# A change to a kernel

A Trainium2 kernel in raw Bass. Each change is traced through the code before it is run; then its result is given, and at the end why.

## The inputs

From the reference program:

~~~python
D_MODEL = 1024
BATCH = 1
SEQ = 256
DEPTH = 1
N_MIXERS = 2
N_ATTN_LAYERS = (DEPTH + N_MIXERS - 1) // N_MIXERS
N_FOURIER_LAYERS = DEPTH // N_MIXERS
N_DIFF_HEADS = 8
DIFF_HEAD_DIM = D_MODEL // N_DIFF_HEADS // 2
DIFF_V_DIM = 2 * DIFF_HEAD_DIM
Q_BLOCK = 128
N_FOURIER_GROUPS = 4
FOURIER_GROUP_DIM = D_MODEL // N_FOURIER_GROUPS
N_EXPERT_GROUPS = 4
EXPERTS_PER_GROUP = 4
N_EXPERTS = N_EXPERT_GROUPS * EXPERTS_PER_GROUP
EXPERT_TOP_K = 2
D_EXPERT = D_MODEL // 2
N_ADA = 6
ADA_INIT_SCALE = 0.5
EPS = 1e-6
N_ATTN_HEADS = 8
ATTN_HEAD_DIM = 64
KV_LATENT = 256
N_IDX_HEADS = 8
IDX_HEAD_DIM = 32
TOPK_MAX = 256
N_RWKV_HEADS = 8
RWKV_HEAD_DIM = 64
DECAY_LORA = 64
AAA_LORA = 64
GATE_LORA = 160
N_GROUPS = 4
EXPERTS_PER_GROUP_2 = 8
N_EXPERTS_2 = N_GROUPS * EXPERTS_PER_GROUP_2
D_EXPERT_2 = 512
TOP_K_EXPERTS = 2
NORM_EPS = 1e-6
GN_EPS = 64e-5
ATTN_W = N_ATTN_HEADS * ATTN_HEAD_DIM
RWKV_W = N_RWKV_HEADS * RWKV_HEAD_DIM
IDX_Q_W = N_IDX_HEADS * IDX_HEAD_DIM
def setup_inputs(seed=0):
    out = dict(first_inputs(seed))
    for name, value in second_inputs(seed + 1).items():
        if name != "x":
            out[name + "_2"] = value
    return out
def setup_inputs(seed=0):
    import zlib
    import numpy as np
    out = dict(_drawn_inputs(seed))
    spreads = {}
    factors = {'norm_mix': 6.666,
     'norm_ffn': 4.158,
     'attn_lam_q1': 3.155,
     'attn_lam_k1': 102.712,
     'attn_lam_q2': 6.639,
     'attn_lam_k2': 8.0,
     'attn_subln': 4.716,
     'router_group_b': 8.0,
     'router_expert_b': 7.964,
     'mix_norm_g_2': 4.313,
     'kv_norm_g_2': 28.621,
     'q_norm_g_2': 30.375,
     'k_norm_g_2': 32.938,
     'rwkv_w2_2': 5.41,
     'rwkv_a0_2': 7.459,
     'rwkv_k_k_2': 200.0,
     'rwkv_k_a_2': 8.0,
     'rwkv_ln_w_2': 200.0,
     'rwkv_ln_b_2': 197.439,
     'moe_norm_g_2': 14.388,
     'router_expert_bias_2': 32.474,
     'rwkv_w0_2': 2.686}
    for name, (base, spread) in spreads.items():
        noise = np.random.default_rng([zlib.crc32(name.encode()), seed]).standard_normal(out[name].shape)
        drawn = base * np.exp(spread * noise) if base else spread * noise
        out[name] = __import__('jax').numpy.asarray(drawn.astype(out[name].dtype))
    for name, factor in factors.items():
        out[name] = (out[name] * factor).astype(out[name].dtype)
    return out
~~~

## The kernel

This version passes the check below. Parts that the changes do not touch are left out, as marked.

~~~python
import math
from contextlib import ExitStack
import numpy as np
import concourse.bass as bass
from concourse import mybir
F32 = mybir.dt.float32
I32 = mybir.dt.int32
ALU = mybir.AluOpType
ACT = mybir.ActivationFunctionType
X = mybir.AxisListType.X
P = 128
S = 256
D = 1024
NT = S // P
KC = D // P
EPS = 1e-6
CELL = 4096
SLOTS = 64
ROUNDS = S // SLOTS
FE = 512
FC = FE // P
# ... lines 22 to 32 left out
def build(nc, inp, out, debug=None, until=99):
    ctx = ExitStack()
    with ctx:
# ... lines 36 to 38 left out
        def sem(name):
            if name not in sems:
                sems[name] = nc.alloc_semaphore(name)
            return sems[name]
# ... lines 43 to 59 left out
        v_step = chain(nc.vector, "v_chain")
        p_step = chain(nc.gpsimd, "p_chain")
        ring = sb("ring", 6 * CELL)
        side = sb("side", 2 * CELL)
        acc = sb("acc", 6 * D)
        tmp = sb("tmp", CELL)
        x_sb = sb("x_sb", NT * D)
        xn_sb = sb("xn_sb", NT * D)
        hT_sb = sb("hT_sb", KC * S)
        gate_rows = sb("gate_rows", 2 * D)
        ident = sb("ident", P)
        ones = sb("ones", P)
        before = sb("before", P)
        headones = sb("headones", P)
        slot_ids = sb("slot_ids", SLOTS)
# ... lines 75 to 78 left out
        modc = sb("modc", 4 * KC)
# ... lines 80 to 85 left out
        rounds_i = sb("rounds_i", 1, I32)
# ... lines 87 to 90 left out
        x3 = x_sb[:, :].rearrange("p (t d) -> p t d", t=NT)
        xn3 = xn_sb[:, :].rearrange("p (t d) -> p t d", t=NT)
        hT = hT_sb[:, :].rearrange("p (c s) -> p c s", c=KC)
        g_b = gate_rows[:, :].rearrange("p (g d) -> p g d", g=2)
# ... lines 95 to 213 left out
        def ada_columns(pe, vecs, bank, name, chunks=None, perm=False):
# ... lines 215 to 237 left out
        def load_sqrt(act, col):
            act.activation(small[:, 16 + col:17 + col], ones[:, 0:1], ACT.Sqrt)
        def rms_scalar(act, n, scr, ready):
            for t in range(NT):
                act.wait_ge(sem(ready[0]), ready[1 + t])
                act.activation(scr[:, t * D:(t + 1) * D], x3[:, t, :], ACT.Square,
                               accum_out=small[:, 8 + t:9 + t]).then_inc(sem("ssq"), 1)
            act.wait_ge(sem("ms_done"), n + 1)
            act.activation(small[:, 12:14], small[:, 10:12], ACT.Sqrt).then_inc(sem("root"), 1)
# ... lines 247 to 288 left out
        def hT_wait(eng, n, c=KC - 1):
# ... lines 290 to 332 left out
        def load_expert(sp, k, cells):
            for i in cells:
                sp.dma_start(ring[:, i * CELL:(i + 1) * CELL], MOE[k][i % 3][i // 3:i // 3 + 1, :, :].rearrange(
                    "o (p c) n -> p (o c n)", p=P)).then_inc(
                    sem(f"moe{k}_loaded{i}"), 16)
# ... lines 338 to 374 left out
                               pattern=[[-1, P]], channel_multiplier=1).then_inc(sem("ident"), 1)
# ... lines 376 to 387 left out
            pe.wait_ge(sem("ident"), 1)
# ... lines 389 to 699 left out
        def load_router(sp, k, wg, we, bg, be):
# ... lines 701 to 705 left out
            if bg is not None:
                sp.dma_start(tmp[:, 2560:2560 + NG], bg.broadcast_to((P, NG))).then_inc(sem(f"router{k}"), 16)
            sp.dma_start(tmp[:, 2560 + NG:2560 + NG + ne], be.broadcast_to((P, ne))).then_inc(sem(f"router{k}"), 16)
        oT = hT
        def residual(v, g, i, name):
# ... lines 711 to 714 left out
            xs = x3[:, t, n * 512:(n + 1) * 512]
            v.tensor_tensor(xs, xs, y, ALU.add).then_inc(sem(name + "_x"), 1)
# ... lines 717 to 765 left out
        def output_scalar(act):
            for step in OT_STEPS:
                if step[0] in OT_SCALAR:
                    act.wait_ge(sem("oT_psum"), OT_STEPS.index(step) + 1)
                    for c in step:
                        act.activation(oT[:, c, :], ps[4 + c // 2][:, (c % 2) * S:(c % 2 + 1) * S], ACT.Copy, scale=sub08).then_inc(
# ... lines 772 to 791 left out
        QROUNDS = S // QSLOTS
        Q_TAB = QROUNDS * NE_MAX + 4
        QUAD_TABLES = [acc[:, i * NT * Q_TAB:(i + 1) * NT * Q_TAB].rearrange("p (t n) -> p t n", t=NT) for i in range(3)]
        GROUP_AT = (4, 0, 2)
        def group(g):
            s_ = g % 4
            return ring[:, GROUP_AT[s_] * CELL:(GROUP_AT[s_] + 2) * CELL] if s_ < 3 else side[:, :]
        def load_group(sp, quad, g):
            j, half = g % 6 // 2, g % 2
# ... lines 801 to 806 stand in the diff
            W_TAB = ROUNDS * ne + 2
            bias = tmp[:, 2560:2560 + NR]
            pos = pos_t[:, 0:NT * W_TAB].rearrange("p (t n) -> p t n", t=NT)
            mask = mask_t[:, 0:NT * W_TAB].rearrange("p (t n) -> p t n", t=NT)
            gate = gate_t[:, 0:NT * W_TAB].rearrange("p (t n) -> p t n", t=NT)
            at = [2600]
            def t2(*dims):
                n = int(np.prod(dims))
                a = tmp[:, at[0]:at[0] + n]
# ... lines 816 to 823 left out
            gm, em, zs, v1, m1, v2, m2, d12, w1, w2, gw = [t2(NT) for _ in range(11)]
            ohg, gs = t2(NT, NG), t2(NT, NG)
            prod = t2(NT, NG, EP)
            esel, e2, oh1, oh2, ew, em_ = [t2(NT, EP) for _ in range(6)]
            cnt, thr, rf = t2(ne), t2(4), t2(4)
            def per(a, n):
                return a.unsqueeze(2).broadcast_to((P, NT, n))
            if True:
                def route_pool(pool):
                    pool.iota(prio, pattern=[[-1, 8]], base=8, channel_multiplier=0,
                              allow_small_or_imprecise_dtypes=True).then_inc(sem("prio"), 1)
                    pool.memset(acc[:, 0:2 * D], 0.0)
                def route_tensor(pe):
                    pe.wait_ge(sem("masked"), k + 1)
                    pe.matmul(ps[1][:, 0:ne], before[:, :], mask[:, 0, 0:ne], start=True, stop=True)
                    pe.matmul(ps[1][:, ne:2 * ne], ones[:, :], mask[:, 0, 0:ne], start=True, stop=False)
                    pe.matmul(ps[1][:, ne:2 * ne], before[:, :], mask[:, 1, 0:ne], start=False, stop=True)
                    pe.matmul(ps[1][:, 2 * ne:3 * ne], ones[:, :], mask[:, 0, 0:ne], start=True, stop=False)
                    pe.matmul(ps[1][:, 2 * ne:3 * ne], ones[:, :], mask[:, 1, 0:ne], start=False, stop=True).then_inc(
# ... lines 843 to 848 left out
                def route_vector(v):
# ... lines 850 to 897 left out
                    for q in range(1, ROUNDS):
                        v.tensor_copy(mask[:, :, q * ne:(q + 1) * ne], mask[:, :, 0:ne])
                        v.tensor_copy(gate[:, :, q * ne:(q + 1) * ne], gate[:, :, 0:ne])
                    if k == 0:
                        gate_add(v, 1, 2)
                    v.wait_ge(sem("places"), k + 1)
                    pp = ps[1][:, 0:NT * ne].rearrange("p (t n) -> p t n", t=NT)
# ... lines 905 to 915 stand in the diff
            pos, mask, gate = QUAD_TABLES
            xg = hT_sb[:, 0:1024].rearrange("p (c n) -> p c n", c=KC)
            outb = hT_sb[:, 1024:2048]
            hid = tmp[:, 0:FE]
            hidT = tmp[:, FE:2 * FE].rearrange("p (f n) -> p f n", f=FC)
            oh = tmp[:, 1024:1280].rearrange("p (t n) -> p t n", t=NT)
            ohw = tmp[:, 1280:1536].rearrange("p (t n) -> p t n", t=NT)
            pT = tmp[:, 1536:1792]
            zero = tmp[:, 1792:1792 + 512]
            y_ps, gate_ps, up_ps, out_ps = ps[0:4], ps[4], ps[5], ps[6:8]
            with nc.Block() as block:
                @block.sync
                def _(sp):
# ... lines 929 to 935 left out
                    rounds = sp.value_load(rounds_i[0:1, 0:1], min_val=1, max_val=QROUNDS)
# ... lines 937 to 945 left out
                def _(pe):
                    rounds = pe.value_load(rounds_i[0:1, 0:1], min_val=1, max_val=QROUNDS)
                    def gather(half):
                        for c in range(4 * half, 4 * half + 4):
                            for t in range(NT):
                                last = pe.matmul((gate_ps, up_ps)[half][:, (c % 4) * P:(c % 4 + 1) * P],
                                                 xn3[:, t, c * P:(c + 1) * P], oh[:, t, :],
                                                 start=(t == 0), stop=(t == NT - 1))
                        last.then_inc(sem("q_gat_psum"), 1)
                    def group_ready(i, g):
                        pe.wait_ge(sem(f"q_loaded{g % 4}"), 48 * i + 16 * (g // 4 + 1))
                    def project(i, g0, bank):
                        for half in range(2):
                            group_ready(i, g0 + half)
                            w = group(g0 + half).rearrange("p (e c n) -> p e c n", e=4, c=4)
                            for c in range(4 * half, 4 * half + 4):
                                for e in range(4):
                                    es = slice(e * QSLOTS, (e + 1) * QSLOTS)
                                    last = pe.matmul(bank[es, :], xg[:, c, es], w[:, e, c % 4, :],
                                                     start=(c == 0), stop=(c == KC - 1))
                            last.then_inc(sem("q_used"), 1)
                    def down(i, g0):
                        for half in range(2):
                            group_ready(i, g0 + half)
                            w = group(g0 + half).rearrange("p (e f n) -> p e f n", e=4, f=2)
                            for h in range(2):
                                for f in range(2 * half, 2 * half + 2):
                                    for e in range(4):
                                        es = slice(e * QSLOTS, (e + 1) * QSLOTS)
                                        last = pe.matmul(out_ps[h][es, :], hidT[:, f, es], w[:, e, f % 2, h * 512:(h + 1) * 512],
                                                         start=(f == 0), stop=(f == FC - 1))
                            last.then_inc(sem("q_used"), 1)
                    def scatter(stop):
                        for t in range(NT):
                            for h in range(2):
                                last = pe.matmul(y_ps[2 * t + h][:, :], pT[:, t * P:(t + 1) * P], outb[:, h * 512:(h + 1) * 512],
                                                 start=False, stop=stop, skip_group_check=True)
                            if stop:
                                last.then_inc(sem("q_y_done"), 1)
# ... lines 985 to 1014 left out
                    pe.wait_ge(sem("q_out0_done"), rounds * NQ + 1)
                    pe.wait_ge(sem("q_out1_done"), rounds * NQ + 1)
                    scatter(True)
                @block.scalar
                def _(act):
                    rounds = act.value_load(rounds_i[0:1, 0:1], min_val=1, max_val=QROUNDS)
                    def take(half, count):
                        act.wait_ge(sem("q_gat_psum"), count)
                        for c in range(4 * half, 4 * half + 4):
                            last = act.activation(xg[:, c, :], (gate_ps, up_ps)[half][:, (c % 4) * P:(c % 4 + 1) * P],
                                                  ACT.Identity, scale=modc[:, 2 * KC + c:2 * KC + c + 1],
                                                  bias=modc[:, 3 * KC + c:3 * KC + c + 1])
                        last.then_inc(sem("q_gat_done"), 1)
# ... lines 1028 to 1037 left out
                def _(v):
                    rounds = v.value_load(rounds_i[0:1, 0:1], min_val=1, max_val=QROUNDS)
# ... lines 1040 to 1069 left out
                    def y_of(g):
                        return tmp[:, 2304 + g * 512:2304 + (g + 1) * 512] if g < 3 else tmp[:, 0:512]
                    for g in range(5):
                        if g < 4:
                            t, h = g // 2, g % 2
                            v.wait_ge(sem("q_y_done"), t + 1)
                            v.tensor_tensor(y_of(g), y_ps[g][:, :], g_b[:, 1, h * 512:(h + 1) * 512], ALU.mult).then_inc(
                                sem("q_gy"), 1)
                        if g:
                            t, h = (g - 1) // 2, (g - 1) % 2
                            v.wait_ge(sem("q_gy"), g)
                            xs = x3[:, t, h * 512:(h + 1) * 512]
                            v.tensor_tensor(xs, xs, y_of(g - 1), ALU.add).then_inc(sem("x_new1"), 1)
        def route_quads():
            k, ne, has_bg = 1, NE_MAX, False
            EP = ne // NG
            NR = NG + ne
            bias = tmp[:, 2560:2560 + NR]
            pos, mask, gate = QUAD_TABLES
# ... lines 1089 to 1100 left out
            gm, em, zs, v1, m1, v2, m2, d12, w1, w2, gw = [t2(NT) for _ in range(11)]
# ... lines 1102 to 1104 left out
            cnt, thr, rf, first_slot = t2(1), t2(QROUNDS), t2(1), t2(QROUNDS)
            def per(a, n):
                return a.unsqueeze(2).broadcast_to((P, NT, n))
            if True:
                def route_pool(pool):
# ... lines 1110 to 1114 left out
                    pool.memset(pos, 0.0).then_inc(sem("prio"), 1)
                    pool.memset(mask, 0.0).then_inc(sem("prio"), 1)
                    pool.memset(gate, 0.0).then_inc(sem("prio"), 1)
                def route_tensor(pe):
# ... lines 1119 to 1123 left out
                    pe.matmul(ps[1][:, 2 * ne:3 * ne], ones[:, :], mask[:, 1, 0:ne], start=False, stop=True).then_inc(
# ... lines 1125 to 1132 left out
                def route_vector(v):
# ... lines 1134 to 1175 left out
                    for t in range(NT):
                        for tab in (mask, gate):
                            v.tensor_copy(tab[:, t, ne:QROUNDS * ne].rearrange("p (q e) -> p q e", q=QROUNDS - 1),
                                          tab[:, t, 0:ne].unsqueeze(1).broadcast_to((P, QROUNDS - 1, ne)))
                    v.wait_ge(sem("places"), k + 1)
                    for t in range(NT):
                        v.tensor_tensor(pos[:, t, 0:QROUNDS * ne].rearrange("p (q e) -> p q e", q=QROUNDS),
                                        ps[1][:, t * ne:(t + 1) * ne].unsqueeze(1).broadcast_to((P, QROUNDS, ne)),
                                        first_slot.unsqueeze(2).broadcast_to((P, QROUNDS, ne)), ALU.subtract)
                    v_step(v.tensor_reduce(cnt, ps[1][:, 2 * ne:3 * ne], X, ALU.max))
                    v_step(v.tensor_tensor(thr, first_slot, cnt.broadcast_to((P, QROUNDS)), ALU.is_lt))
# ... lines 1187 to 1193 stand in the diff
            mask = mask_t[:, 0:NT * W_TAB].rearrange("p (t n) -> p t n", t=NT)
            gate = gate_t[:, 0:NT * W_TAB].rearrange("p (t n) -> p t n", t=NT)
            xg = hT_sb[:, 0:1024].rearrange("p (c n) -> p c n", c=KC)
            outb = hT_sb[:, 1024:2048]
            hid = tmp[:, 0:FE]
            hidT = tmp[:, FE:2 * FE].rearrange("p (f n) -> p f n", f=FC)
# ... lines 1200 to 1206 stand in the diff
            def odd(e, j, par):
                return par == 1 and j == 0 and e in SPARE
            def flat(e, j, par):
                if odd(e, j, par):
                    return side[:, SPARE[e] * CELL:(SPARE[e] + 1) * CELL]
                return ring[:, (3 * e + j) * CELL:(3 * e + j + 1) * CELL]
            def dst(e, j, par):
                if odd(e, j, par):
                    return side[:, SPARE[e] * CELL:(SPARE[e] + 1) * CELL].rearrange("p (c n) -> p c n", c=KC)
                return expert_cell(3 * e + j)
            def loaded(e, j, par):
                return sem(f"moe{n}_odd{e}" if odd(e, j, par) else f"moe{n}_loaded{3 * e + j}")
            def wait_loaded(pe, e, j, i, par):
                own = j == 0 and e in SPARE
                pe.wait_ge(loaded(e, j, par), 16 * i + 16 if own else 32 * i + 16 * par + 16)
            def load_weights(sp, e, j, pair, par):
                w = MOE[k][j][bass.ds(2 * pair + e, 1), :, :].rearrange("o (p c) n -> p (o c n)", p=P)
                sp.dma_start(flat(e, j, par), w).then_inc(loaded(e, j, par), 16)
            def load_spared(sp, pair, it, par):
                if not isinstance(it, int):
                    sp.wait_ge(sem("gate_used" + n), it - 1)
                for e in SPARE:
                    load_weights(sp, e, 0, pair, par)
            def load_rest(sp, pair, it, par):
                for j in range(3):
                    for e in range(2):
# ... lines 1233 to 1417 stand in the diff
                if not isinstance(it, int) or it:
                    eng.wait_ge(sem("ada2_row_used"), it)
                eng.dma_start(ws, inp["ada_w_2"][0][bass.ds(it * P, P), 0:2 * D]).then_inc(sem("ada2_row_loaded"), 16)
            else:
                eng.wait_ge(sem("ada2_row_loaded"), 16 * it + 16)
                eng.scalar_tensor_tensor(a, ws, cond[:, bass.ds(it + KC, 1)], a, ALU.mult, ALU.add).then_inc(
                    sem("ada2_row_used"), 1)
        def after_first(sp, last_pair):
            sp.dma_start(g_b[:, 0, :], inp["norm_final"].rearrange("(a n) -> a n", a=1).broadcast_to((P, D))).then_inc(
                sem("nf_loaded"), 16)
            load_ada2(sp, 0)
# ... lines 1429 to 1440 stand in the diff
                attention_pool(pool)
                output_pool(pool)
                route_pool(pool)
            @block.tensor
            def _(pe):
                start_tensor(pe)
# ... lines 1447 to 1466 stand in the diff
        give_back()
        COUNTED = {
            "pj_psum": ("pj_q", "pj_q", "pj_kv", "pj_qi", "pj_ki"),
# ... lines 1470 to 1486 left out
        MIX_CELLS = 4
# ... lines 1488 to 1492 left out
        def p2_load(sp, i, dst, src):
            sp.dma_start(dst, src).then_inc(sem(f"p2_loaded{i % MIX_CELLS}"), 16)
# ... lines 1495 to 1510 left out
        def shifted_own(act, m):
            n = 32 if m == 14 else P
            act.wait_ge(sem("pj_shift"), m + 1)
            act.activation(mixed[0:n, m, :], ps[SHIFT_BANKS[m]][0:n, 0:S], ACT.Copy, scale=omm[0:n, m:m + 1]).then_inc(
# ... lines 1515 to 1546 left out
        count = [0] * MIX_CELLS
# ... lines 1548 to 1577 left out
        if True:
# ... lines 1579 to 1627 left out
            def project_tensor(pe):
# ... lines 1629 to 1663 left out
                        dots(pe, u)
                    shifted_product(pe, m)
# ... lines 1666 to 1672 stand in the diff
                    act.wait_ge(sem("pj_psum"), at("pj_q", t + 1))
                    act.activation(q_tok[:, t, :], ps[t][:, :], ACT.Copy).then_inc(sem("pj_out"), 1)
                act.wait_ge(sem("pj_psum"), at("pj_kv", 1))
                act.activation(tmp[:, 1024:1536], ps[2][:, :], ACT.Copy).then_inc(sem("pj_out"), 1)
                act.wait_ge(sem("pj_out"), at("pj_q_out", 2))
                act.activation(acc[:, 4096:5120], tmp[:, 0:1024], ACT.Square).then_inc(sem("pj_out"), 1)
# ... lines 1679 to 1687 left out
                act.activation(tmp[:, 1536:2048], ps[3][:, :], ACT.Copy).then_inc(sem("pj_out"), 1)
                act.wait_ge(sem("pj_psum"), at("pj_ki", 1))
                act.activation(kiT, ps[4][:, 0:S], ACT.Copy).then_inc(sem("pj_out"), 1)
                act.activation(w_idx, ps[4][:, S:S + 16], ACT.Copy, scale=1.0 / 16.0).then_inc(sem("pj_out"), 1)
# ... lines 1692 to 2532 left out
            def _(sp):
                project_sync(sp)
                sparse_sync(sp)
                recur_sync(sp)
                scan_sync(sp)
                merge_sync(sp)
            @block.gpsimd
            def _(pool):
                project_pool(pool)
                sparse_pool(pool)
                prepare_pool(pool)
                recur_pool(pool)
                merge_pool(pool)
                quads_pool(pool)
            @block.tensor
            def _(pe):
                project_tensor(pe)
                sparse_tensor(pe)
                prepare_tensor(pe)
                recur_tensor(pe)
                scan_tensor(pe)
                merge_tensor(pe)
                quads_tensor(pe)
            @block.scalar
            def _(act):
                project_scalar(act)
                sparse_scalar(act)
                prepare_scalar(act)
                recur_scalar(act)
                scan_scalar(act)
                merge_scalar(act)
                quads_scalar(act)
            @block.vector
            def _(v):
                project_vector(v)
                sparse_vector(v)
                prepare_vector(v)
                recur_vector(v)
                scan_vector(v)
                merge_vector(v)
                quads_vector(v)
# ... lines 2574 to 2597 left out
~~~

## The check

Each version is built for the chip and then run in the instruction-level simulator with its race detector on. The run must end, and the outputs must be finite and agree with the reference within bounds. A version can fail by a data race, a semaphore race, a deadlock, NaN or inf, wrong values, a read of memory that it has not written, or a refusal by the build. The simulator fills memory that was never written with NaN and refuses most reads of bytes that still belong to an earlier tile. The race detector takes semaphore waits and drains, with what follows from them, as order. Queue order serves between TensorE's matmuls and transposes, except in the row-tile case below; on another engine it does not order a compute instruction's write after an earlier compute instruction's read, whatever the distance. It also counts as data races, when nothing orders them, two engines on one PSUM bank and 32-partition quadrant, reads included; two matmuls from different row tiles of one tiling mode into one bank and quadrant; and two Pool instructions in which different Q7 cores both read or both write the same 16 partitions, the cores being counted from each operand's start partition. A wait on an engine's compute instruction covers its earlier compute instructions. Most reads of SBUF or PSUM bytes last written under another tensor's name are refused, padding included.

## Change 1, to the kernel above

~~~diff
--- before.py
+++ after.py
@@ -801,6 +801,13 @@
             w = MOE[1][j][bass.ds(4 * quad, 4), :, :].rearrange("e (p c) n -> p e (c n)", p=P)
             sp.dma_start(group(g).rearrange("p (e m) -> p e m", e=4), w[:, :, half * 2048:(half + 1) * 2048]).then_inc(
                 sem(f"q_loaded{g % 4}"), 16)
+        def pair_slots(v, flat_out, pos, tab):
+            out_ = flat_out.rearrange("p (t n) -> p t n", t=NT)
+            for e in range(2):
+                for t in range(NT):
+                    last = v.tensor_scalar(out_[:, t, e * SLOTS:(e + 1) * SLOTS], slot_ids[:, :], pos[:, t, e:e + 1],
+                                           tab[:, t, e:e + 1], ALU.is_equal, ALU.mult)
+            return last
         def route(k, ne, has_bg):
             EP = ne // NG
             NR = NG + ne
@@ -905,11 +912,13 @@
                     for q in range(ROUNDS):
                         v.tensor_scalar(pos[:, :, q * ne:(q + 1) * ne], pp, -float(q * SLOTS), None, ALU.add)
                     v_step(v.tensor_reduce(cnt[:, 0:1], ps[1][:, 2 * ne:3 * ne], X, ALU.max))
+                    pair_slots(v, tmp[:, 1024:1280], pos, mask).then_inc(sem(f"oh_first{k}"), 1)
                     for q in range(1, ROUNDS):
                         v_step(v.tensor_scalar(thr[:, q:q + 1], cnt[:, 0:1], float(q * SLOTS), None, ALU.is_gt))
                     v_step(v.tensor_tensor(rf[:, 0:1], thr[:, 1:2], thr[:, 2:3], ALU.add))
                     v_step(v.tensor_tensor(rf[:, 0:1], rf[:, 0:1], thr[:, 3:4], ALU.add))
-                    v_step(v.tensor_scalar(rounds_i[:, :], rf[:, 0:1], 1.0, None, ALU.add))
+                    v.tensor_scalar(rounds_i[:, :], rf[:, 0:1], 1.0, None, ALU.add).then_inc(sem(f"rounds{k}"), 1)
+                    pair_slots(v, tmp[:, 1280:1536], pos, gate).then_inc(sem(f"oh_done{k}"), 1)
             return route_pool, route_tensor, route_scalar, route_vector
         def experts_quads(afterwards):
             NQ = NE_MAX // 4
@@ -1187,7 +1196,7 @@
                     v_step(v.tensor_reduce(rf, thr, X, ALU.add))
                     v_step(v.tensor_scalar(rounds_i[:, :], rf, 1.0, None, ALU.max))
             return route_pool, route_tensor, route_scalar, route_vector
-        def experts(k, ne, sides=None, afterwards=None, ahead=True):
+        def experts(k, ne, sides, afterwards):
             NP = ne // 2
             W_TAB = ROUNDS * ne + 2
             pos = pos_t[:, 0:NT * W_TAB].rearrange("p (t n) -> p t n", t=NT)
@@ -1200,7 +1209,6 @@
             oh = tmp[:, 1024:1280].rearrange("p (t n) -> p t n", t=NT)
             ohw = tmp[:, 1280:1536].rearrange("p (t n) -> p t n", t=NT)
             pT = tmp[:, 1536:1792]
-            zero = tmp[:, 1792:1792 + 512]
             y_ps, gate_ps, up_ps, out_ps = ps[0:4], ps[4], ps[5], ps[6:8]
             n = f"{k}"
             SPARE = {0: {0: 1}, 1: {0: 0, 1: 1}}[k]
@@ -1233,185 +1241,173 @@
                         if j or e not in SPARE:
                             sp.wait_ge(sem(("gate_used", "up_used", "down_used")[j] + n), it)
                             load_weights(sp, e, j, pair, par)
-            with nc.Block() as block:
-                @block.sync
-                def _(sp):
-                    if not ahead:
-                        load_expert(sp, k, (0, 3, 1, 4, 2, 5))
-                    if sides is not None:
-                        sides(sp, 0)
-                    load_spared(sp, 1, 1, 1)
-                    with sp.Fori(1, NP // 2) as i:
-                        for par in (1, 0):
-                            it = 2 * i - par
-                            load_spared(sp, it + 1, it + 1, 1 - par)
-                            load_rest(sp, it, it, par)
-                            if sides is not None:
-                                sides(sp, it)
-                    load_rest(sp, NP - 1, NP - 1, 1)
-                    if sides is not None:
-                        sides(sp, NP - 1)
-                    rounds = sp.value_load(rounds_i[0:1, 0:1], min_val=1, max_val=ROUNDS)
-                    with sp.If(rounds > 1):
-                        with sp.Fori(1, rounds) as q:
-                            with sp.Fori(0, NP // 2) as i:
-                                for par in range(2):
-                                    load_spared(sp, 2 * i + par, q * NP + 2 * i + par, par)
-                                    load_rest(sp, 2 * i + par, q * NP + 2 * i + par, par)
-                    sp.nop()
-                    if afterwards is not None:
-                        afterwards(sp, rounds * NP)
-                @block.tensor
-                def _(pe):
-                    rounds = pe.value_load(rounds_i[0:1, 0:1], min_val=1, max_val=ROUNDS)
-                    def gather(half):
-                        for c in range(4 * half, 4 * half + 4):
-                            for t in range(NT):
-                                last = pe.matmul((gate_ps, up_ps)[half][:, (c % 4) * P:(c % 4 + 1) * P],
-                                                 xn3[:, t, c * P:(c + 1) * P], oh[:, t, :],
-                                                 start=(t == 0), stop=(t == NT - 1))
-                        last.then_inc(sem("gat_psum" + n), 1)
-                    def project(j, bank, par):
-                        for c in range(KC):
+            def count_rounds(eng):
+                eng.wait_ge(sem("rounds" + n), 1)
+                return eng.value_load(rounds_i[0:1, 0:1], min_val=1, max_val=ROUNDS)
+            def pairs_sync(sp):
+                sp.wait_ge(sem("rounds" + n), 1)
+                sides(sp, 0)
+                load_spared(sp, 1, 1, 1)
+                with sp.Fori(1, NP // 2) as i:
+                    for par in (1, 0):
+                        it = 2 * i - par
+                        load_spared(sp, it + 1, it + 1, 1 - par)
+                        load_rest(sp, it, it, par)
+                        sides(sp, it)
+                load_rest(sp, NP - 1, NP - 1, 1)
+                sides(sp, NP - 1)
+                rounds = count_rounds(sp)
+                with sp.If(rounds > 1):
+                    with sp.Fori(1, rounds) as q:
+                        with sp.Fori(0, NP // 2) as i:
+                            for par in range(2):
+                                load_spared(sp, 2 * i + par, q * NP + 2 * i + par, par)
+                                load_rest(sp, 2 * i + par, q * NP + 2 * i + par, par)
+                sp.nop()
+                afterwards(sp, rounds * NP)
+            def pairs_tensor(pe):
+                def gather(half):
+                    for c in range(4 * half, 4 * half + 4):
+                        for t in range(NT):
+                            last = pe.matmul((gate_ps, up_ps)[half][:, (c % 4) * P:(c % 4 + 1) * P],
+                                             xn3[:, t, c * P:(c + 1) * P], oh[:, t, :],
+                                             start=(t == 0), stop=(t == NT - 1))
+                    last.then_inc(sem("gat_psum" + n), 1)
+                def project(j, bank, par, gathered=None):
+                    for c in range(KC):
+                        if gathered is not None and c % 4 == 0:
+                            pe.wait_ge(sem("gat_done" + n), gathered + c // 4 + 1)
+                        for e in range(2):
+                            last = pe.matmul(bank[e * SLOTS:(e + 1) * SLOTS, :], xg[:, c, e * SLOTS:(e + 1) * SLOTS],
+                                             dst(e, j, par)[:, c, :], start=(c == 0), stop=(c == KC - 1))
+                    return last
+                def down():
+                    for h in range(2):
+                        for f in range(FC):
                             for e in range(2):
-                                last = pe.matmul(bank[e * SLOTS:(e + 1) * SLOTS, :], xg[:, c, e * SLOTS:(e + 1) * SLOTS],
-                                                 dst(e, j, par)[:, c, :], start=(c == 0), stop=(c == KC - 1))
-                        return last
-                    def down():
+                                last = pe.matmul(out_ps[h][e * SLOTS:(e + 1) * SLOTS, :],
+                                                 hidT[:, f, e * SLOTS:(e + 1) * SLOTS],
+                                                 dst(e, 2, 0)[:, f, h * 512:(h + 1) * 512],
+                                                 start=(f == 0), stop=(f == FC - 1))
+                        if h == 0:
+                            last.then_inc(sem("out0_psum" + n), 1)
+                    last.then_inc(sem("down_used" + n), 1)
+                def own_rows():
+                    pe.wait_ge(sem("rounds" + n), 1)
+                    for t in range(NT):
                         for h in range(2):
-                            for f in range(FC):
-                                for e in range(2):
-                                    last = pe.matmul(out_ps[h][e * SLOTS:(e + 1) * SLOTS, :],
-                                                     hidT[:, f, e * SLOTS:(e + 1) * SLOTS],
-                                                     dst(e, 2, 0)[:, f, h * 512:(h + 1) * 512],
-                                                     start=(f == 0), stop=(f == FC - 1))
-                        last.then_inc(sem("down_used" + n), 1)
-                    def scatter(stop):
-                        for t in range(NT):
-                            for h in range(2):
-                                last = pe.matmul(y_ps[2 * t + h][:, :], pT[:, t * P:(t + 1) * P], outb[:, h * 512:(h + 1) * 512],
-                                                 start=False, stop=stop, skip_group_check=True)
-                            if stop:
-                                last.then_inc(sem("y_done" + n), 1)
-                    pe.wait_ge(sem("moe_zero" + n), 1)
-                    for b in range(4):
-                        pe.matmul(y_ps[b][:, :], zero[:, 0:P], zero, start=True, stop=False, skip_group_check=True)
-                    pe.wait_ge(sem("oh_done" + n), 1)
+                            pe.matmul(y_ps[2 * t + h][:, :], ident[:, :], x3[:, t, h * 512:(h + 1) * 512],
+                                      start=True, stop=False, skip_group_check=True)
+                def scatter(h, stop):
+                    for t in range(NT):
+                        last = pe.matmul(y_ps[2 * t + h][:, :], pT[:, t * P:(t + 1) * P], outb[:, h * 512:(h + 1) * 512],
+                                         start=False, stop=stop, skip_group_check=True)
+                        if stop:
+                            last.then_inc(sem("y_done" + n), 1)
+                def pair(i, par):
+                    it = 2 * i + par
+                    for e in range(2):
+                        wait_loaded(pe, e, 0, i, par)
+                    project(0, gate_ps, par, 2 * it).then_inc(sem("gate_used" + n), 1)
+                    if isinstance(it, int) and it == 0:
+                        own_rows()
+                    else:
+                        pe.wait_ge(sem("out0_done" + n), it)
+                        scatter(0, False)
+                        pe.wait_ge(sem("out1_done" + n), it)
+                        scatter(1, False)
+                    pe.wait_ge(sem("oh_done" + n), it + 1)
+                    for t in range(NT):
+                        last = pe.transpose(out_ps[1][:, t * P:(t + 1) * P], ohw[:, t, :], ident[:, :])
+                    last.then_inc(sem("pT_psum" + n), 1)
+                    for e in range(2):
+                        wait_loaded(pe, e, 1, i, par)
+                    project(1, up_ps, par).then_inc(sem("up_used" + n), 1)
+                    pe.wait_ge(sem("hid_done" + n), it + 1)
+                    for f in range(FC):
+                        last = pe.transpose(out_ps[0][:, f * P:(f + 1) * P], hid.rearrange("p (q f) -> p f q", f=FC)[:, f, :], ident[:, :])
+                    last.then_inc(sem("hidT_psum" + n), 1)
+                    pe.wait_ge(sem("oh_done" + n), it + 2)
                     gather(0)
                     gather(1)
-                    with pe.Fori(0, rounds * (NP // 2)) as i:
-                        for par in range(2):
-                            it = 2 * i + par
-                            pe.wait_ge(sem("gat_done" + n), 2 * it + 2)
-                            for e in range(2):
-                                wait_loaded(pe, e, 0, i, par)
-                            project(0, gate_ps, par).then_inc(sem("gate_used" + n), 1)
-                            pe.wait_ge(sem("out0_done" + n), it + 1)
-                            pe.wait_ge(sem("out1_done" + n), it + 1)
-                            pe.wait_ge(sem("pT_done" + n), it + 1)
-                            scatter(False)
-                            pe.wait_ge(sem("oh_done" + n), it + 1)
-                            for t in range(NT):
-                                last = pe.transpose(out_ps[1][:, t * P:(t + 1) * P], ohw[:, t, :], ident[:, :])
-                            last.then_inc(sem("pT_psum" + n), 1)
-                            for e in range(2):
-                                wait_loaded(pe, e, 1, i, par)
-                            project(1, up_ps, par).then_inc(sem("up_used" + n), 1)
-                            pe.wait_ge(sem("hid_done" + n), it + 1)
-                            for f in range(FC):
-                                last = pe.transpose(out_ps[0][:, f * P:(f + 1) * P], hid.rearrange("p (q f) -> p f q", f=FC)[:, f, :], ident[:, :])
-                            last.then_inc(sem("hidT_psum" + n), 1)
-                            pe.wait_ge(sem("oh_done" + n), it + 2)
-                            gather(0)
-                            gather(1)
-                            pe.wait_ge(sem("pT_done" + n), it + 2)
-                            pe.wait_ge(sem("hidT_done" + n), it + 1)
-                            for e in range(2):
-                                wait_loaded(pe, e, 2, i, par)
-                            down()
-                    pe.wait_ge(sem("out0_done" + n), rounds * NP + 1)
-                    pe.wait_ge(sem("out1_done" + n), rounds * NP + 1)
-                    scatter(True)
-                @block.scalar
-                def _(act):
-                    rounds = act.value_load(rounds_i[0:1, 0:1], min_val=1, max_val=ROUNDS)
-                    def take(half, count):
-                        act.wait_ge(sem("gat_psum" + n), count)
-                        for c in range(4 * half, 4 * half + 4):
-                            last = act.activation(xg[:, c, :], (gate_ps, up_ps)[half][:, (c % 4) * P:(c % 4 + 1) * P],
-                                                  ACT.Identity, scale=modc[:, 2 * KC + c:2 * KC + c + 1],
-                                                  bias=modc[:, 3 * KC + c:3 * KC + c + 1])
-                        last.then_inc(sem("gat_done" + n), 1)
-                    take(0, 1)
-                    take(1, 2)
-                    with act.Fori(0, rounds * NP) as it:
-                        act.wait_ge(sem("gate_used" + n), it + 1)
-                        act.activation(hid, gate_ps[:, :], ACT.Sigmoid).then_inc(sem("sig_done" + n), 1)
-                        take(0, 2 * it + 3)
-                        take(1, 2 * it + 4)
-                        act.wait_ge(sem("down_used" + n), it + 1)
-                        act.activation(outb[:, 512:1024], out_ps[1][:, :], ACT.Copy).then_inc(sem("out1_done" + n), 1)
-                    if k == 0:
-                        load_sqrt(act, 1)
-                @block.vector
-                def _(v):
-                    rounds = v.value_load(rounds_i[0:1, 0:1], min_val=1, max_val=ROUNDS)
-                    def slots_of(col):
-                        for e in range(2):
-                            for t in range(NT):
-                                if isinstance(col, int):
-                                    p1, m1, g1 = [a[:, t, col + e:col + e + 1] for a in (pos, mask, gate)]
-                                else:
-                                    p1, m1, g1 = [a[:, t, bass.ds(col + e, 1)] for a in (pos, mask, gate)]
-                                v.tensor_scalar(oh[:, t, e * SLOTS:(e + 1) * SLOTS], slot_ids[:, :], p1, m1,
-                                                ALU.is_equal, ALU.mult)
-                                last = v.tensor_scalar(ohw[:, t, e * SLOTS:(e + 1) * SLOTS], slot_ids[:, :], p1, g1,
-                                                       ALU.is_equal, ALU.mult)
-                        last.then_inc(sem("oh_done" + n), 1)
-                    def body(it, side):
-                        v.wait_ge(sem("sig_done" + n), it + 1)
-                        v.tensor_tensor(hid, gate_ps[:, :], hid, ALU.mult).then_inc(sem("silu" + n), 1)
-                        v.wait_ge(sem("pT_psum" + n), it + 1)
-                        v.tensor_copy(pT, out_ps[1][:, 0:256]).then_inc(sem("pT_done" + n), 1)
-                        slots_of(2 * it + 2)
-                        v.wait_ge(sem("silu" + n), it + 1)
-                        v.wait_ge(sem("up_used" + n), it + 1)
-                        v.tensor_tensor(hid, up_ps[:, :], hid, ALU.mult).then_inc(sem("hid_done" + n), 1)
-                        v.wait_ge(sem("hidT_psum" + n), it + 1)
-                        v.tensor_copy(hidT, out_ps[0][:, :].rearrange("p (f n) -> p f n", f=FC)).then_inc(
-                            sem("hidT_done" + n), 1)
-                        if side is not None:
-                            side(v, it)
-                        v.wait_ge(sem("down_used" + n), it + 1)
-                        v.tensor_copy(outb[:, 0:512], out_ps[0][:, :]).then_inc(sem("out0_done" + n), 1)
-                    v.memset(zero, 0.0).then_inc(sem("moe_zero" + n), 1)
-                    slots_of(0)
-                    v.memset(pT, 0.0).then_inc(sem("pT_done" + n), 1)
-                    v.memset(outb[:, 0:512], 0.0).then_inc(sem("out0_done" + n), 1)
-                    v.memset(outb[:, 512:1024], 0.0).then_inc(sem("out1_done" + n), 1)
-                    if sides is None:
-                        with v.Fori(0, rounds * NP) as it:
-                            body(it, None)
-                    else:
-                        with v.Fori(0, NP) as it:
-                            body(it, sides)
-                        with v.If(rounds > 1):
-                            with v.Fori(NP, rounds * NP) as it:
-                                body(it, None)
-                        v.nop()
-                    def y_of(g):
-                        return tmp[:, 2304 + g * 512:2304 + (g + 1) * 512] if g < 3 else tmp[:, 0:512]
-                    for g in range(5):
-                        if g < 4:
-                            t, h = g // 2, g % 2
-                            v.wait_ge(sem("y_done" + n), t + 1)
-                            v.tensor_tensor(y_of(g), y_ps[g][:, :], g_b[:, 1, h * 512:(h + 1) * 512], ALU.mult).then_inc(
-                                sem("gy" + n), 1)
-                        if g:
-                            t, h = (g - 1) // 2, (g - 1) % 2
-                            v.wait_ge(sem("gy" + n), g)
-                            xs = x3[:, t, h * 512:(h + 1) * 512]
-                            v.tensor_tensor(xs, xs, y_of(g - 1), ALU.add).then_inc(sem("x_new" + n), 1)
+                    pe.wait_ge(sem("pT_done" + n), it + 1)
+                    pe.wait_ge(sem("hidT_done" + n), it + 1)
+                    for e in range(2):
+                        wait_loaded(pe, e, 2, i, par)
+                    down()
+                pe.wait_ge(sem("oh_first" + n), 1)
+                gather(0)
+                gather(1)
+                pair(0, 0)
+                pair(0, 1)
+                rounds = count_rounds(pe)
+                with pe.Fori(1, rounds * (NP // 2)) as i:
+                    pair(i, 0)
+                    pair(i, 1)
+                for h in range(2):
+                    pe.wait_ge(sem(f"out{h}_done" + n), rounds * NP)
+                    scatter(h, True)
+            def pairs_scalar(act):
+                def take(half, count):
+                    act.wait_ge(sem("gat_psum" + n), count)
+                    for c in range(4 * half, 4 * half + 4):
+                        last = act.activation(xg[:, c, :], (gate_ps, up_ps)[half][:, (c % 4) * P:(c % 4 + 1) * P],
+                                              ACT.Identity, scale=modc[:, 2 * KC + c:2 * KC + c + 1],
+                                              bias=modc[:, 3 * KC + c:3 * KC + c + 1])
+                    last.then_inc(sem("gat_done" + n), 1)
+                take(0, 1)
+                take(1, 2)
+                rounds = count_rounds(act)
+                with act.Fori(0, rounds * NP) as it:
+                    act.wait_ge(sem("gate_used" + n), it + 1)
+                    act.activation(hid, gate_ps[:, :], ACT.Sigmoid).then_inc(sem("sig_done" + n), 1)
+                    take(0, 2 * it + 3)
+                    take(1, 2 * it + 4)
+                load_sqrt(act, 1)
+                for h in range(2):
+                    act.wait_ge(sem("y_done" + n), 2 * h + 2)
+                    act.activation(x3[:, 1, h * 512:(h + 1) * 512], y_ps[2 + h][:, :], ACT.Copy).then_inc(sem("x_new" + n), 1)
+            def pairs_vector(v):
+                def slots_of(col):
+                    for e in range(2):
+                        for t in range(NT):
+                            p1, m1, g1 = [a[:, t, bass.ds(col + e, 1)] for a in (pos, mask, gate)]
+                            v.tensor_scalar(oh[:, t, e * SLOTS:(e + 1) * SLOTS], slot_ids[:, :], p1, m1,
+                                            ALU.is_equal, ALU.mult)
+                            last = v.tensor_scalar(ohw[:, t, e * SLOTS:(e + 1) * SLOTS], slot_ids[:, :], p1, g1,
+                                                   ALU.is_equal, ALU.mult)
+                    last.then_inc(sem("oh_done" + n), 1)
+                def body(it, side):
+                    v.wait_ge(sem("sig_done" + n), it + 1)
+                    v.tensor_tensor(hid, gate_ps[:, :], hid, ALU.mult).then_inc(sem("silu" + n), 1)
+                    v.wait_ge(sem("pT_psum" + n), it + 1)
+                    v.tensor_copy(pT, out_ps[1][:, 0:256]).then_inc(sem("pT_done" + n), 1)
+                    slots_of(2 * it + 2)
+                    v.wait_ge(sem("silu" + n), it + 1)
+                    v.wait_ge(sem("up_used" + n), it + 1)
+                    v.tensor_tensor(hid, up_ps[:, :], hid, ALU.mult).then_inc(sem("hid_done" + n), 1)
+                    v.wait_ge(sem("hidT_psum" + n), it + 1)
+                    v.tensor_copy(hidT, out_ps[0][:, :].rearrange("p (f n) -> p f n", f=FC)).then_inc(
+                        sem("hidT_done" + n), 1)
+                    if side is not None:
+                        side(v, it)
+                    v.wait_ge(sem("out0_psum" + n), it + 1)
+                    v.tensor_tensor(outb[:, 0:512], out_ps[0][:, :], g_b[:, 1, 0:512], ALU.mult).then_inc(
+                        sem("out0_done" + n), 1)
+                    v.wait_ge(sem("down_used" + n), it + 1)
+                    v.tensor_tensor(outb[:, 512:1024], out_ps[1][:, :], g_b[:, 1, 512:1024], ALU.mult).then_inc(
+                        sem("out1_done" + n), 1)
+                rounds = count_rounds(v)
+                with v.Fori(0, NP) as it:
+                    body(it, sides)
+                with v.If(rounds > 1):
+                    with v.Fori(NP, rounds * NP) as it:
+                        body(it, None)
+                v.nop()
+                for h in range(2):
+                    v.wait_ge(sem("y_done" + n), 2 * h + 1)
+                    v.tensor_copy(x3[:, 0, h * 512:(h + 1) * 512], y_ps[h][:, :]).then_inc(sem("x_new" + n), 1)
+            return pairs_sync, pairs_tensor, pairs_scalar, pairs_vector
         def ada2_side(eng, it):
             ws, a = acc[:, 2 * D:4 * D], acc[:, 0:2 * D]
             if eng is nc.sync:
@@ -1429,12 +1425,14 @@
             sp.wait_ge(sem("gate_used0"), last_pair)
             load_ada2(sp, 1)
         route_pool, route_tensor, route_scalar, route_vector = route(0, 16, True)
+        pairs_sync, pairs_tensor, pairs_scalar, pairs_vector = experts(0, 16, ada2_side, after_first)
         with nc.Block() as block:
             @block.sync
             def _(sp):
                 start_sync(sp)
                 attention_sync(sp)
                 output_sync(sp)
+                pairs_sync(sp)
             @block.gpsimd
             def _(pool):
                 start_pool(pool)
@@ -1447,20 +1445,21 @@
                 attention_tensor(pe)
                 output_tensor(pe)
                 route_tensor(pe)
+                pairs_tensor(pe)
             @block.scalar
             def _(act):
                 start_scalar(act)
                 attention_scalar(act)
                 output_scalar(act)
                 route_scalar(act)
+                pairs_scalar(act)
             @block.vector
             def _(v):
                 start_vector(v)
                 attention_vector(v)
                 output_vector(v)
                 route_vector(v)
-        if until > 4:
-            experts(0, 16, sides=ada2_side, afterwards=after_first)
+                pairs_vector(v)
         if debug and until <= 5:
             debug(nc, sem, locals())
             return
@@ -1666,7 +1665,7 @@
                 for m in range(4, SHIFT_NOW):
                     shifted_product(pe, m)
             def project_scalar(act):
-                rms_scalar(act, 2, xn_sb, ("x_new0", 2, 4))
+                rms_scalar(act, 2, xn_sb, ("x_new0", 4, 4))
                 rms_scalar(act, 3, xn_sb, ("x_ready", 1, 1))
                 hT_scalar(act, 2)
                 for t in range(NT):
~~~

### Trace

1. Hunks in order.
- `pair_slots` added: eight `tensor_scalar` instructions over two calls, reading `slot_ids`, `pos`, and `mask` or `gate`, writing 256 columns of `tmp`.
- `route_vector` tail: one-hots for pair 0 go to `tmp[:, 1024:1280]` (`oh_first0`) and `tmp[:, 1280:1536]` (`oh_done0`). The `rounds_i` write now increments `rounds0`.
- `experts` signature: `sides` and `afterwards` become required, `ahead` goes.
- `zero` removed.
- The expert body becomes `pairs_sync/tensor/scalar/vector`, with no Block of its own. `own_rows` seeds `ps[0:4]` from `ident` and `x3`; the gate row multiplies `outb`; `out0_psum0` is new; `y_done0` order changes; scalar and vector copy `y_ps` into `x3`.
- The four functions are appended to the first Block for sync, tensor, scalar and vector. The pool list gains nothing.
- `rms_scalar` waits on `x_new0` at 4 and 4 instead of 2 and 4.

2. One-hots. `v_step(v.tensor_reduce(cnt...))` follows the `pos` writes, so its wait covers them, and the earlier `mask` and `gate` copies. `pair_slots` then reads finished tables. Columns `e:e+1` for e=0,1 match the old `slots_of(0)`. `oh_done0` is 1 before the loop, then 2 after body 0, as `pe.wait_ge(sem("oh_done" + n), it + 2)` needs. Does body 0 overwrite `oh` while the first gather reads it? `slots_of(2)` follows the wait on `pT_psum0` at 1, which PE increments after the gathers and the `ohw` transposes. Closed.

3. `rounds_i`. Its input `rf` is finished by `v_step`, and every engine that loads it passes `eng.wait_ge(sem("rounds" + n), 1)`. Only one increment is printed. Closed.

4. Tensor and scalar handshake, `it`=0. The gathers fill `ps[4]` and `ps[5]`; `gat_psum0` reaches 1, then 2. Scalar takes half 0, then half 1, giving `gat_done0` 1 and 2. `project` at c=0 waits for 1: the half in `gate_ps` has been read, so overwriting bank 4 is ordered. At c=4 it waits for 2, so `xg` chunks 4 to 7 exist. `gate_used0` 1 releases the sigmoid. The next take waits for `gat_psum0` 3, after both projections have read `xg`. At `it`=1 the gathered value is 2 and the waits are 3 and 4. In the final trip with one round, `it`=7, they are 15 and 16, supplied by takes 15 and 16. No cycle.

5. Vector and PSUM. `down` at h=0 increments `out0_psum0`, so vector reads bank 6 while PE writes bank 7: different banks. The bank 7 read waits on `down_used0`. At `it`=1, PE waits `out0_done0` 1 and `out1_done0` 1 before scatter and before transposing into bank 7. Body 0 writes `pT` once; body 1 rewrites it only after `pT_psum0` 2, behind both scatters of trip 1. `outb` is rewritten after `out0_psum0` 2, also behind them. With one round the final waits are `out0_done0` and `out1_done0` at 8, exactly eight bodies. Closed.

6. Seed. Does `own_rows` overwrite routing results in `ps[1]` that are still read? The last printed reads are the `pos` writes and the `cnt` reduction, both ahead of the `rounds0` increment, and `own_rows` waits for it. `start=True` clears the `has_written` bits of each whole bank and overwrites the elements written, as the Trainium skill's PSUM page states; all 512 columns are written, so later scatters accumulate onto `x3`. Sum over slots of `pT * (out * g)` plus x equals the old `y * g + x`, since `g_b` varies by column only. Values agree.

7. Output. `scatter(0, True)` gives `y_done0` 1 and 2 for banks 0 and 2; `scatter(1, True)` gives 3 and 4 for banks 1 and 3. Vector waits 1 and 3 for banks 0 and 1; scalar waits 2 and 4 for banks 2 and 3. Each matches its reader. `x_new0` now has two incrementers, yet 4 is the full count, so `rms_scalar` at 4 is unambiguous.

8. What did the removed Block boundary order? Routing and experts were in separate Blocks; now they share one. The side work in `body` is `ada2_side`, with `ws, a = acc[:, 2 * D:4 * D], acc[:, 0:2 * D]`. Vector does:
`eng.wait_ge(sem("ada2_row_loaded"), 16 * it + 16)`
`eng.scalar_tensor_tensor(a, ws, cond[...], a, ALU.mult, ALU.add)`.
At `it`=0 the threshold is 16, and `a` (acc columns 0 to 2047) is both read and written.

9. Who clears `a`? `route_pool` does: `pool.iota(prio, ...).then_inc(sem("prio"), 1)` and then `pool.memset(acc[:, 0:2 * D], 0.0)`. The memset carries no increment. Both lines stand whole, with `def route_tensor` directly after.

10. Does any semaphore carry the memset's completion to vector?
- A wait on `prio` covers the iota and earlier Pool work, not the later memset.
- `ada2_row_loaded` is raised by sync's DMA into columns 2048 to 4095. In `pairs_sync`, sync waited before that DMA only for `rounds0`, which vector raised, so that wait carries no Pool event after the iota.
- `sig_done0`, `pT_psum0`, `up_used0` and `hidT_psum0` come from scalar and PE, and nothing in their functions waits on Pool after routing.
- `route_pool(pool)` is the last Pool call in this Block, so no later Pool increment can cover the memset.

The memset writes acc 0:2048 while vector's first `scalar_tensor_tensor` reads and writes the same bytes, with no path between them. The skill's overview says that engines run in parallel and synchronise only through semaphores. The memset may well finish long before body 0 in time, but a detector that takes only waits and drains as order still sees two unordered accesses.

11. Could the sync side share the fault? `ws` starts at column 2048, outside the memset. Its DMA follows `rounds0`; earlier readers of that range are in lines left out. `afterwards` writes `g_b[:, 0, :]` after `rounds0`, while the new multiplies read `g_b[:, 1, :]`, a separate row. Earlier readers of `ps[4]` and `ps[5]` in attention and output are partly left out and are not decided here.

12. Weighing. The handshakes, counts and arithmetic of the new pair loop close, and no hang or wrong sum appears. The Pool memset of `acc[:, 0:2 * D]` against vector's accumulation in the same Block is unordered on every schedule; formerly the separation of the Blocks stood between them. The forecast is a reported data race on `acc` at the first side step.

Verdict before the run: it fails with a data race (chance of passing: 5 in 100).

### Result

The version failed with a data race.

~~~text
RaceCondition: Single-core race (core 0)
READ(acc) without proper synchronization with prior op WRITE(acc) which is Pool instruction #24, but this READ is only synchronized with Pool instructions through #23.
Prior Instruction I-382 :  PL Memset out=[dt.float32@acc_set:[[6144, 128], [1, 2048]]] mode=Const constant=0 
Current Instruction I-2423 : DVE TensorScalarPtr out=[dt.float32@acc_set:[[6144, 128], [1, 2048]]] in=[dt.float32@acc_set+2048:[[6144, 128], [1, 2048]], dt.float32@cond_set:R[DVE_tmp_2428][[16, 128], [1, 1]], dt.float32@acc_set:[[6144, 128], [1, 2048]]] op0=AluOpType.mult reverse0=False op1=AluOpType.add reverse1=False apply_transpose=False is_tensor_scalar_addr=False is_scalar_tensor_tensor=True is_tensor_tensor_scan=False negate_second_output=False  update:S[ada2_row_used]++1
  F
~~~

## Trying a fix

Steps 8 to 10 found this: I-382, Pool instruction #24, is the memset; I-2423 is the side accumulation, ordered only through #23, likely the iota. The message is cut after its update field. Issuing the memset before the iota lets `prio` cover both without another semaphore.

~~~diff
--- before.py
+++ after.py
@@ -838,7 +838,7 @@
             if True:
                 def route_pool(pool):
+                    pool.memset(acc[:, 0:2 * D], 0.0)
                     pool.iota(prio, pattern=[[-1, 8]], base=8, channel_multiplier=0,
                               allow_small_or_imprecise_dtypes=True).then_inc(sem("prio"), 1)
-                    pool.memset(acc[:, 0:2 * D], 0.0)
                 def route_tensor(pe):
                     pe.wait_ge(sem("masked"), k + 1)
~~~

Vector's order through #23 will now include the memset, because a wait on the iota covers earlier Pool instructions. The count of `prio` stays the same, and no wait lies between the swapped lines, so earlier users of `acc` keep their order. The remaining risk is a second race exposed by the removed Block boundary, on `acc`, `ring`, `side` or a PSUM bank whose earlier users are left out. The odds favour a pass. Chance of passing: 72 in 100.

The patched version passed the check.

The pass confirms that ordering the memset before the first side step removes the reported race, and no second fault showed. The wait that orders vector after the iota stands on left-out lines, as do the earlier users of `acc`; the message and the pass speak for them. The patched version was not run on a chip. The patch cures the fault and keeps the whole change. It gives up a small freedom: whatever waits on `prio` now also waits for the memset, although only the side step needs it. Moving the increment from the iota to the memset would give the same cover.

## Why change 1 failed

The rule is the Trainium skill's overview: engines run in parallel and synchronise only through semaphores. In the kernel before the change, the boundary before the expert code's own `with nc.Block() as block:` protected these lines. A chip has the same unordered pair, and a late memset would erase accumulated terms. In practice the memset probably ends long before the first side step, so actual damage there is not shown.

The trace in hindsight. Steps 8 to 10 decided it. Step 1 miscounts: each call of `pair_slots` writes 256 columns of `tmp`, so the two calls write 512 together. Step 5 puts both waits before the scatters, but `scatter(0, False)` follows only the wait on `out0_done0`; the wait on `out1_done0` comes after it. That is enough, because of `outb`, `scatter(0, False)` reads only `outb[:, 0:512]`. Step 11 left earlier readers of `ps[4]`, `ps[5]` and acc from column 2048 open, on left-out lines; the patched version passes with only the memset and the iota exchanged, so the simulator finds no race there.

To carry over. When code moves out of its own Block into the Block of its producers, list every read and write that the old boundary ordered against a conflicting access of the moved code, above all last instructions without an increment such as a Pool memset, and find the wait or other order that now covers each.
